# Opening of the trunk kernel reworked: load order, row statistics, layer-0 modulation and the first query products under one timeline

A Trainium2 kernel in Tile, reviewed for correctness before it was run.

## The reference

~~~python
import jax, jax.numpy as jnp
from jax import lax
import numpy as np
D_MODEL = 1024
BATCH = 1
SEQ = 1024
DEPTH = 2
GRID_W = 64
CTX_LEN = 256
HEAD_DIM = 64
N_Q_HEADS = 16
N_KV_HEADS = 4
Q_PER_KV = N_Q_HEADS // N_KV_HEADS
D_ATTN = N_Q_HEADS * HEAD_DIM
D_KV = N_KV_HEADS * HEAD_DIM
D_LRU = D_MODEL
LRU_BLOCKS = 16
LRU_BLOCK = D_LRU // LRU_BLOCKS
CONV_W = 4
CONV_PAD_LEFT = 2
LRU_C = 8.0
ROPE_THETA = 10000.0
Q_BLOCK = 128
EPS = 1e-6
D_IN = 2 * D_ATTN + 2 * D_KV + 2 * D_LRU + 2 * D_MODEL
kernel_name = "hybrid_gqa_rglru_dit_trunk"
def rmsnorm(u, g):
    u32 = u.astype(jnp.float32)
    y = u32 * lax.rsqrt(jnp.mean(u32 * u32, axis=-1, keepdims=True) + EPS)
    return (y * g.astype(jnp.float32)).astype(u.dtype)
def modulation(cond, w_mod, b_mod):
    m = jax.nn.silu(cond) @ w_mod + b_mod
    shift, scale, gate = jnp.split(m, 3, axis=-1)
    if cond.ndim == 2:
        shift, scale, gate = shift[:, None, :], scale[:, None, :], gate[:, None, :]
    return shift, scale, gate
def split_proj(p):
    sizes = (D_ATTN, D_KV, D_KV, D_ATTN, D_LRU, D_LRU, 2 * D_MODEL)
    points = [sum(sizes[:i + 1]) for i in range(len(sizes) - 1)]
    return jnp.split(p, points, axis=-1)
def axial_rope(u, rows, cols):
    half = HEAD_DIM // 2
    quarter = half // 2
    freqs = ROPE_THETA ** (-jnp.arange(quarter, dtype=jnp.float32) / quarter)
    def rot(seg, pos):
        ang = pos.astype(jnp.float32)[:, None] * freqs
        cos = jnp.cos(ang)[None, :, None, :]
        sin = jnp.sin(ang)[None, :, None, :]
        s = seg.astype(jnp.float32)
        s1, s2 = s[..., :quarter], s[..., quarter:]
        return jnp.concatenate([s1 * cos - s2 * sin, s2 * cos + s1 * sin], axis=-1)
    out = jnp.concatenate([rot(u[..., :half], rows), rot(u[..., half:], cols)], axis=-1)
    return out.astype(u.dtype)
def gqa(q, k, v):
    s = jnp.einsum('bqkgd,bskd->bkgqs', q, k).astype(jnp.float32)
    p = jax.nn.softmax(s, axis=-1).astype(v.dtype)
    return jnp.einsum('bkgqs,bskd->bqkgd', p, v)
def latent_attention(q, k_all, v_all):
    B, n = q.shape[0], q.shape[1]
    nb = n // Q_BLOCK
    qb = q.reshape(B, nb, Q_BLOCK, N_KV_HEADS, Q_PER_KV, HEAD_DIM).swapaxes(0, 1)
    o = lax.map(lambda qblk: gqa(qblk, k_all, v_all), qb)
    return o.swapaxes(0, 1).reshape(B, n, D_ATTN)
def centred_conv(u, w, b):
    n = u.shape[1]
    up = jnp.pad(u, ((0, 0), (CONV_PAD_LEFT, CONV_W - 1 - CONV_PAD_LEFT), (0, 0)))
    out = up[:, 0:n] * w[0]
    for j in range(1, CONV_W):
        out = out + up[:, j:j + n] * w[j]
    return out + b
def block_diag(u, w):
    ub = u.reshape(u.shape[:-1] + (LRU_BLOCKS, LRU_BLOCK))
    return jnp.einsum('bnhi,hij->bnhj', ub, w).reshape(u.shape)
def lru_coeffs(u, w_gates, b_gates, lam):
    u32 = u.astype(jnp.float32)
    r = jax.nn.sigmoid(block_diag(u32, w_gates[0].astype(jnp.float32)) + b_gates[0].astype(jnp.float32))
    i = jax.nn.sigmoid(block_diag(u32, w_gates[1].astype(jnp.float32)) + b_gates[1].astype(jnp.float32))
    log_a = -LRU_C * r * jax.nn.softplus(-lam.astype(jnp.float32))
    a = jnp.exp(log_a)
    b = jnp.sqrt(-jnp.expm1(2.0 * log_a)) * (i * u32)
    return a, b
def _scan_combine(left, right):
    a1, b1 = left
    a2, b2 = right
    return a1 * a2, a2 * b1 + b2
def linear_scan(a, b, h0, reverse):
    if h0 is not None:
        idx = -1 if reverse else 0
        b = b.at[:, idx].add(a[:, idx] * h0)
    _, h = lax.associative_scan(_scan_combine, (a, b), reverse=reverse, axis=1)
    return h
def lru_branch(u_ctx, u_lat, conv_w, conv_b, w_gates, b_gates, lam, need_ctx):
    uc = centred_conv(u_ctx, conv_w, conv_b)
    ul = centred_conv(u_lat, conv_w, conv_b)
    h_ctx_dirs, h_lat_dirs = [], []
    for d, rev in enumerate((False, True)):
        a_c, b_c = lru_coeffs(uc, w_gates[d], b_gates[d], lam[d])
        h_c = linear_scan(a_c, b_c, None, rev)
        h_end = h_c[:, 0] if rev else h_c[:, -1]
        a_l, b_l = lru_coeffs(ul, w_gates[d], b_gates[d], lam[d])
        h_lat_dirs.append(linear_scan(a_l, b_l, h_end, rev))
        h_ctx_dirs.append(h_c)
    y_lat = (h_lat_dirs[0] + h_lat_dirs[1]).astype(u_lat.dtype)
    y_ctx = (h_ctx_dirs[0] + h_ctx_dirs[1]).astype(u_ctx.dtype) if need_ctx else None
    return y_ctx, y_lat
def merge_branches(o_attn, g_attn, o_lru, g_lru, g_merge, w_a_out, w_b_out, w_out):
    ya = (o_attn * jax.nn.silu(g_attn)) @ w_a_out
    yb = (o_lru * jax.nn.silu(g_lru)) @ w_b_out
    gma, gmb = jnp.split(g_merge, 2, axis=-1)
    return (jax.nn.sigmoid(gma) * ya + jax.nn.sigmoid(gmb) * yb) @ w_out
def setup_inputs(seed: int = 0) -> dict:
    key = jax.random.key(seed)
    ks = jax.random.split(key, 20)
    def nrm(k, shape, s):
        return jax.random.normal(k, shape, jnp.float32) * s
    a0 = jax.random.uniform(ks[14], (DEPTH, 2, D_LRU), jnp.float32, minval=0.9, maxval=0.999)
    return {
        "x": nrm(ks[0], (BATCH, SEQ, D_MODEL), 1.0),
        "c": nrm(ks[1], (BATCH, D_MODEL), 1.0),
        "ctx": nrm(ks[2], (BATCH, CTX_LEN, D_MODEL), 1.0),
        "c_ctx": nrm(ks[3], (D_MODEL,), 1.0),
        "norm_g": 1.0 + nrm(ks[4], (DEPTH, D_MODEL), 0.05),
        "w_mod": nrm(ks[5], (DEPTH, D_MODEL, 3 * D_MODEL), 0.5 * D_MODEL ** -0.5),
        "b_mod": nrm(ks[6], (DEPTH, 3 * D_MODEL), 0.01),
        "w_in": nrm(ks[7], (DEPTH, D_MODEL, D_IN), D_MODEL ** -0.5),
        "q_norm_g": 1.0 + nrm(ks[8], (DEPTH, HEAD_DIM), 0.05),
        "k_norm_g": 1.0 + nrm(ks[9], (DEPTH, HEAD_DIM), 0.05),
        "conv_w": nrm(ks[10], (DEPTH, CONV_W, D_LRU), CONV_W ** -0.5),
        "conv_b": nrm(ks[11], (DEPTH, D_LRU), 0.01),
        "lru_gate_w": nrm(ks[12], (DEPTH, 2, 2, LRU_BLOCKS, LRU_BLOCK, LRU_BLOCK), LRU_BLOCK ** -0.5),
        "lru_gate_b": nrm(ks[13], (DEPTH, 2, 2, D_LRU), 0.01),
        "lru_lambda": jnp.log(a0) - jnp.log1p(-a0),
        "w_a_out": nrm(ks[15], (DEPTH, D_ATTN, D_MODEL), D_ATTN ** -0.5),
        "w_b_out": nrm(ks[16], (DEPTH, D_LRU, D_MODEL), D_LRU ** -0.5),
        "w_out": nrm(ks[17], (DEPTH, D_MODEL, D_MODEL), D_MODEL ** -0.5),
    }
def reference(x, c, ctx, c_ctx, norm_g, w_mod, b_mod, w_in, q_norm_g, k_norm_g, conv_w, conv_b,
              lru_gate_w, lru_gate_b, lru_lambda, w_a_out, w_b_out, w_out):
    B, n, _ = x.shape
    L = ctx.shape[1]
    ROWS = n // GRID_W
    rows = jnp.broadcast_to(jnp.arange(ROWS)[:, None], (ROWS, GRID_W)).reshape(-1)
    cols = jnp.broadcast_to(jnp.arange(GRID_W)[None, :], (ROWS, GRID_W)).reshape(-1)
    scale = HEAD_DIM ** -0.5
    for l in range(DEPTH):
        need_ctx = l < DEPTH - 1
        sh_l, sc_l, gt_l = modulation(c, w_mod[l], b_mod[l])
        sh_c, sc_c, gt_c = modulation(c_ctx, w_mod[l], b_mod[l])
        h_lat = rmsnorm(x, norm_g[l]) * (1.0 + sc_l) + sh_l
        h_ctx = rmsnorm(ctx, norm_g[l]) * (1.0 + sc_c) + sh_c
        q_l, k_l, v_l, ga_l, u_l, gb_l, gm_l = split_proj(h_lat @ w_in[l])
        q_c, k_c, v_c, ga_c, u_c, gb_c, gm_c = split_proj(h_ctx @ w_in[l])
        q_l = axial_rope(rmsnorm(q_l.reshape(B, n, N_Q_HEADS, HEAD_DIM), q_norm_g[l]), rows, cols) * scale
        k_l = axial_rope(rmsnorm(k_l.reshape(B, n, N_KV_HEADS, HEAD_DIM), k_norm_g[l]), rows, cols)
        v_l = v_l.reshape(B, n, N_KV_HEADS, HEAD_DIM)
        k_c = rmsnorm(k_c.reshape(B, L, N_KV_HEADS, HEAD_DIM), k_norm_g[l])
        v_c = v_c.reshape(B, L, N_KV_HEADS, HEAD_DIM)
        k_all = jnp.concatenate([k_c, k_l], axis=1)
        v_all = jnp.concatenate([v_c, v_l], axis=1)
        o_lat = latent_attention(q_l, k_all, v_all)
        lru_c, lru_l = lru_branch(u_c, u_l, conv_w[l], conv_b[l], lru_gate_w[l], lru_gate_b[l],
                                  lru_lambda[l], need_ctx)
        x = x + gt_l * merge_branches(o_lat, ga_l, lru_l, gb_l, gm_l, w_a_out[l], w_b_out[l], w_out[l])
        if need_ctx:
            q_c = rmsnorm(q_c.reshape(B, L, N_Q_HEADS, HEAD_DIM), q_norm_g[l]) * scale
            o_ctx = gqa(q_c.reshape(B, L, N_KV_HEADS, Q_PER_KV, HEAD_DIM), k_c, v_c).reshape(B, L, D_ATTN)
            ctx = ctx + gt_c * merge_branches(o_ctx, ga_c, lru_c, gb_c, gm_c, w_a_out[l], w_b_out[l], w_out[l])
    return x
_drawn_inputs = setup_inputs
def setup_inputs(seed=0):
    import zlib
    import numpy as np
    out = dict(_drawn_inputs(seed))
    spreads = {}
    factors = {'ctx': 6.576,
     'c_ctx': 3.161,
     'norm_g': 3.872,
     'b_mod': 5.01,
     'q_norm_g': 8.0,
     'k_norm_g': 8.0,
     'conv_b': 8.0,
     'lru_gate_b': 8.0}
    for name, (base, spread) in spreads.items():
        noise = np.random.default_rng([zlib.crc32(name.encode()), seed]).standard_normal(out[name].shape)
        drawn = base * np.exp(spread * noise) if base else spread * noise
        out[name] = __import__('jax').numpy.asarray(drawn.astype(out[name].dtype))
    for name, factor in factors.items():
        out[name] = (out[name] * factor).astype(out[name].dtype)
    return out
~~~

## The kernel before

This version passed the check below.

Parts that the change does not touch are left out, as marked.

~~~python
import heapq
import itertools
from contextlib import ExitStack
import numpy as np
import concourse.bass as bass
import concourse.tile as tile
from concourse import mybir
from concourse._compat import with_exitstack
import concourse._compat as _compat
def _warn_once_fixed(msg, *args, **kwargs):
    pass
_compat.warn_once_per_call_stack = _warn_once_fixed
_compat.log.warn_once_per_call_stack = _warn_once_fixed
try:
    import concourse.bass as _b
    _b.log.warn_once_per_call_stack = _warn_once_fixed
except Exception:
    pass
F32 = mybir.dt.float32
F32R = mybir.dt.float32r
AF = mybir.ActivationFunctionType
OP = mybir.AluOpType
AX = mybir.AxisListType
PSUM = bass.MemoryType.PSUM
DRAM = bass.MemoryType.DRAM
D = 1024
SEQ = 1024
CTX = 256
TOK = SEQ + CTX
DEPTH = 2
KT = 8
EPS = 1e-6
Q0, K0, V0, GA0, U0, GB0, GMA0, GMB0 = 0, 8, 10, 12, 20, 28, 36, 44
CH = {"L0": (256, 512), "L1": (768, 512), "C": (0, 256)}
PC = {}
# ... lines 36 to 40 left out
PW = _n
def r32(ap):
    return ap.bitcast(F32)
class Timeline:
    def __init__(self):
        self.now, self.n, self.heap, self.due, self.late = 0.0, 0, [], None, set()
    def at(self, delay, fn, late=False):
        self.n += 1
        base = self.now if self.due is None else self.due
        heapq.heappush(self.heap, (base + delay, self.n, fn))
        if late:
            self.late.add(self.n)
    def step(self):
        self.due, _, fn = heapq.heappop(self.heap)
        fn()
        self.due = None
    def pump(self):
        while self.heap and self.heap[0][0] <= self.now:
            self.step()
    def fill(self, gen):
        for _ in gen:
            self.pump()
    def drain(self, keep_late=False):
        kept = []
        while self.heap:
# ... lines 66 to 72 left out
def trunk_kernel(ctx: ExitStack, tc: tile.TileContext, xT, cc, par, wmod, win, wgate, wo,
                 rope_c, rope_s, out):
    nc = tc.nc
    V, S, G, DMA = nc.vector, nc.scalar, nc.gpsimd, nc.sync
    ctx.enter_context(tc.manual_schedule(engines={mybir.EngineType.PE}))
    tl = Timeline()
    const = ctx.enter_context(tc.tile_pool(name="const", bufs=1))
    wpool = ctx.enter_context(tc.tile_pool(name="wts", bufs=2))
    hpool = ctx.enter_context(tc.tile_pool(name="hid", bufs=1))
    ring = ctx.enter_context(tc.tile_pool(name="ring", bufs=1))
    psum = ctx.enter_context(tc.tile_pool(name="psum", bufs=1, space=PSUM))
    dram = ctx.enter_context(tc.tile_pool(name="scratch", bufs=1, space=DRAM))
    def ptile(tag, name):
        tag = "s" if tag == "g" else tag
        bufs = {"s": 6, "av": 2}[tag]
        return psum.tile([128, 512], F32, name=name, tag=tag, bufs=bufs)
    banks = {"order": ["g"], "i": 0}
    def use_banks(*tags):
        banks["order"], banks["i"] = tags, 0
    def gbank(name):
        banks["i"] += 1
        return ptile(banks["order"][banks["i"] % len(banks["order"])], name)
    def mix(name):
        return ring.tile([128, 1286], F32, name=name, tag="mix", bufs=4)
    def sm(name, dt=F32):
        return ring.tile([128, 512], dt, name=name, tag="sm", bufs=3)
    def mm(o, a, b, start, stop, cost=None):
        n = 1
        for d in b.shape[1:]:
# ... lines 102 to 112 left out
    par_sb = const.tile([128, DEPTH, PW], F32, name="par")
    gate_c, lam_c = PC["gate_b"][0], PC["lam"][0]
    DMA.dma_start(par_sb[:, :, 0:gate_c + 16], par[:, :, 0:gate_c + 16])
    cc_sb = const.tile([128, KT, 2], F32, name="cc")
    DMA.dma_start(cc_sb, cc)
    ones = const.tile([128, 1], F32, name="ones")
    V.memset(ones, 1.0)
    sel32 = const.tile([128, 32], F32, name="sel32")
# ... lines 121 to 123 left out
    ones32 = const.tile([128, 32], F32, name="ones32")
    V.memset(ones32, 1.0)
    ident = const.tile([128, 128], F32, name="ident")
# ... lines 127 to 129 left out
    sel4 = const.tile([128, 2], F32, name="sel4")
# ... lines 131 to 138 left out
    csp = const.tile([128, KT, 32], F32, name="csp")
    V.memset(csp, 0.0)
    V.tensor_scalar(csp[:, :, 0:2], cs, 0.5, None, op0=OP.mult)
    for l in range(DEPTH):
        gq8[l] = const.tile([128, 1], F32, name=f"gq8{l}")
# ... lines 144 to 150 left out
    def recurrent_consts(l):
        lam = p(l, "lam", 0, 16)
        t = sm("spt")[:, 0:96].rearrange("p (a b) -> p a b", a=6)
        V.tensor_scalar(t[:, 1], lam, -1.0, None, op0=OP.mult)
        V.tensor_max(t[:, 0], lam, t[:, 1])
        S.activation(t[:, 1], t[:, 0], AF.Exp, scale=-1.0)
        V.tensor_scalar(t[:, 2], t[:, 1], 2.0, None, op0=OP.add)
        V.reciprocal(t[:, 3], t[:, 2])
# ... lines 159 to 164 left out
        V.scalar_tensor_tensor(t[:, 4], t[:, 4], 2.0, t[:, 2], op0=OP.mult, op1=OP.mult)
        V.tensor_scalar(t[:, 5], lam, -1.0, 0.0, op0=OP.mult, op1=OP.max)
        V.tensor_add(t[:, 4], t[:, 4], t[:, 5])
        sp = const.tile([128, 2, 16], F32, name=f"sp{l}")
# ... lines 169 to 171 left out
        hb = const.tile([128, 32], F32, name=f"hgb{l}")
        V.tensor_scalar(hb, p(l, "gate_b", 0, 32), 0.5, None, op0=OP.mult)
        hgb[l] = hb
    def split(dst_hi, dst_lo, src, hi_eng="v", lo_eng="v"):
# ... lines 176 to 179 left out
        else:
            S.activation(dst_hi, src, AF.Copy)
        (V if lo_eng == "v" else G).tensor_sub(dst_lo, src, r32(dst_hi))
    def gm_order(l):
        rest = [o + t for t in range(8) for o in (GMB0, GMA0)]
        order, last = rest[:1], rest.pop()
        rest = rest[1:]
        for i in range(22):
            t = max(0, int((i - 1) / 2.44 + 0.49))
            if round(2.44 * t + 1) == i and t < 8:
                order.append(GA0 + t)
            else:
                order.append(rest.pop(0))
        assert not rest and len(order) == 23
        return order + [last]
    seq = []
    for l in range(DEPTH):
        seq += [win[l, Q0 + t] for t in range(8)] + [win[l, K0 + t] for t in range(2)]
        for t in range(8):
            seq += [win[l, U0 + t], win[l, GB0 + t]]
        seq += [win[l, o] for o in gm_order(l)]
        for half in range(2):
            for i in (1, 0, 2):
                seq += [wo[l, i, j] for j in range(8)]
    raws, ready, pos = {}, {}, [0]
    weng = ["a"]
    def w_load(i):
        if i < len(seq) and i not in raws:
            raws[i] = []
            for h in range(2):
                raw = wpool.tile([128, 4, 128], F32, name="wraw", tag="wraw", bufs=3)
                DMA.dma_start(raw.rearrange("p k n -> p (k n)"), seq[i][:, 512 * h:512 * h + 512])
                raws[i].append(raw)
    def w_split(i):
        if i < len(seq) and i not in ready:
            w_load(i)
            hi = wpool.tile([128, KT, 128], F32R, name="whi", tag="whi")
            lo = wpool.tile([128, KT, 128], F32R, name="wlo", tag="wlo")
            for h, raw in enumerate(raws[i]):
                split(hi[:, 4 * h:4 * h + 4], lo[:, 4 * h:4 * h + 4], raw, weng[0], "v")
            ready[i] = hi, lo
    def w_next():
        i = pos[0]
        pos[0] += 1
        w_split(i)
        return i, ready[i]
    def w_ahead(i):
        w_split(i + 1)
        tl.at(3.5, lambda: w_load(i + 2))
    def gemm(ps, w, h, n):
        hi, lo = w
        xh, xl = h
        for k in range(KT):
            mm(ps[:, :n], hi[:, k], xh[:, k, :n], k == 0, False)
            mm(ps[:, :n], hi[:, k], xl[:, k, :n], False, False)
            mm(ps[:, :n], lo[:, k], xh[:, k, :n], False, k == KT - 1)
            yield
    def gemm_tile(h, chs, evac):
        i, w = w_next()
        w_ahead(i)
        for c in chs:
            ps = gbank("gps")
            yield from gemm(ps, w, h[c], CH[c][1])
            evac(c, ps)
    mods = {}
    def mod_start(l):
        mods[l] = [const.tile([128, 24, 2], F32, name=f"m{l}"), None, None]
    def mod_done(l, i, n, ps):
        m = mods[l][0]
        V.tensor_add(m[:, i:i + n], ps[:, 0:2 * n].rearrange("p (j s) -> p j s", s=2),
                     p(l, "b_mod", i, n)[:, :, None].to_broadcast([128, n, 2]))
        if 8 <= i < 16:
            if mods[l][1] is None:
                mods[l][1] = const.tile([128, 8, 2], F32, name=f"ma{l}")
            V.scalar_tensor_tensor(mods[l][1][:, i - 8:i - 8 + n], m[:, i:i + n], 1.0,
                                   p(l, "norm_g", i - 8, n)[:, :, None].to_broadcast([128, n, 2]),
                                   op0=OP.add, op1=OP.mult)
        if i + n == 24:
            gt = mods[l][2] = const.tile([128, 8, 2], F32, name=f"mg{l}")
            V.tensor_scalar(gt, m[:, 16:24], 0.5, None, op0=OP.mult)
    def mod_half(ps, half, wm, n):
        for k in range(4):
            mm(ps[32 * k:32 * k + 32, :n], csp[:, 4 * half + k], wm[:, k], half == 0, half == 1, 0.215 * n / 512)
    def modulation(l, b, half, wm, box):
        if half == 0:
            box["ps"] = ptile("s", "modps")
        mod_half(box["ps"], half, wm, 512)
        tl.pump()
        if half == 1:
            mod_turn(l, 4 * b, 4, box["ps"], 1.0)
    def mod_turn(l, i, n, ps, wait):
        row = sm("mrow")
        S.activation(row[:, 0:n * 128], ps[:, 0:n * 128], AF.Copy)
        def turn():
            pt = ptile("s", "modpt")
            for j in range(n):
                mm(pt[:, 2 * j:2 * j + 2], row[:, j * 128:(j + 1) * 128], sel4, True, True, 0.2)
            mod_done(l, i, n, pt)
        tl.at(wait, turn)
    def modulation_side(l, blocks):
        for hb in [2 * b + i for b in blocks for i in range(2)]:
            wms = []
            for half in range(2):
                wm = mix("wm")[:, 0:1024].rearrange("p (k n) -> p k n", k=4)
                DMA.dma_start(wm, wmod[l, half * 512:half * 512 + 512, hb * 256:(hb + 1) * 256]
                              .rearrange("(k p) n -> p k n", p=128))
                wms.append(wm)
                for _ in range(3):
                    yield
            for _ in range(4):
                yield
            ps = ptile("av", "modps")
            for half in range(2):
                mod_half(ps, half, wms[half], 256)
            mod_turn(l, 2 * hb, 2, ps, 3.0)
            for _ in range(4):
                yield
    HS = {"L0": ("h0", "h1"), "L1": ("h2", "h3"), "C": ("c0", "c1")}
    H = {}
    def htile(tag, n):
        return hpool.tile([128, KT, n], F32R, name=tag, tag=tag, bufs=1)
    sqa = {}
    def sq_add(work, c, j, x):
        n = CH[c][1]
        if j == 0:
            sqa[c] = hpool.tile([128, 512], F32, name="sqa", tag=HS[c][0], bufs=1)
            S.activation(sqa[c][:, :n], x, AF.Square)
        else:
            sq = sm("sq")
            S.activation(sq[:, :n], x, AF.Square)
            V.tensor_add(sqa[c][:, :n], sqa[c][:, :n], sq[:, :n])
    def rsqrt_small(ss, scale, t):
        V.tensor_scalar(t[:, 1], ss, scale, EPS, op0=OP.mult, op1=OP.add)
        S.activation(t[:, 2], t[:, 1], AF.Sqrt)
        V.reciprocal(t[:, 3], t[:, 2])
# ... lines 315 to 317 left out
    def norm_chunk(l, c, xs, gap):
        off, n = CH[c]
        nt = n // 128
        st = 1 if c == "C" else 0
        box = {}
        def sums():
            box["ss"] = ptile("av", "ssn")
            for j in range(nt):
                mm(box["ss"][:, j:j + 1], sqa[c][:, j * 128:(j + 1) * 128], ones, True, True)
            t = const.tile([128, 4, 4], F32, name="rst", tag="rst", bufs=2)
            rsqrt_small(box["ss"][:, :nt], 1.0 / D, t[:, :, :nt])
            box["r"] = t
            tl.at(2.5, bcast)
        def bcast():
            box["rb"] = ptile("av", "rb")
            for j in range(nt):
                mm(box["rb"][:, j * 128:(j + 1) * 128],
                   box["r"][:, 0, j:j + 1].to_broadcast([128, 128]), ident, True, True)
            H[c] = htile(HS[c][0], n), htile(HS[c][1], n)
            for k in range(KT):
                tl.at(0.5 + k * gap, lambda k=k: make(k))
        def make(k):
            a, m = mods[l][1], mods[l][0]
            hi, lo = H[c]
            xn = sm("xn")
            V.scalar_tensor_tensor(xn[:, :n], xs[:, k, :n], a[:, k, st:st + 1], box["rb"][:, :n],
                                   op0=OP.mult, op1=OP.mult)
            S.activation(hi[:, k], xn[:, :n], AF.Identity, bias=m[:, k, st:st + 1])
            V.scalar_tensor_tensor(lo[:, k], xn[:, :n], m[:, k, st:st + 1], r32(hi[:, k]),
                                   op0=OP.add, op1=OP.subtract)
        return sums
    def dtile(l, name, shape):
        return dram.tile(shape, F32, name=f"{name}_{l}")
    def och_of(l):
        return ("L0", "L1") if l == DEPTH - 1 else ("L0", "C", "L1")
    ALL = ("L0", "C", "L1")
    class Group:
        def __init__(self, l, tiles, g, chs, store, name):
            self.l, self.tiles, self.g, self.chs, self.store = l, tiles, g, chs, store
            self.qg, self.work = {}, None
            self.parts, self.sq = [chs], {}
            self.o0 = 0 if "C" in chs else CTX
            self.n = TOK - self.o0
            self.rows = [dtile(l, f"{name}{t}", [2, 2, self.n]) for t in tiles]
        def evac(self, i, c, ps):
            off, n = CH[c]
            if i not in self.qg:
                self.qg[i] = mix("qg")
            S.activation(self.qg[i][:, off:off + n], ps[:, :n], AF.Copy, scale=self.g)
            part = next(p_ for p_ in self.parts if c in p_)
            o = min(CH[x][0] for x in part)
            if (i, o) not in self.sq:
                self.sq[i, o] = self.work().tile([128, TOK], F32, name="sqq", tag="sqq") if self.work else mix("sqq")
            S.activation(self.sq[i, o][:, off - o:off - o + n], ps[:, :n], AF.Square)
            if c == part[-1]:
                tl.at(7.0, lambda: self.sums(i, part, o))
        def sums(self, i, part, o):
            sq, w = self.sq.pop((i, o)), sum(CH[c][1] for c in part) // 4
            ss = ptile("av", "ssq")
            for x in range(4):
                mm(ss[32 * x:32 * x + 32, :w], sel32, sq[:, x * w:x * w + w], True, True, 0.05 + 0.43 * w / 1024)
            row = sm("qrow")
            S.activation(row[:, :w], ss[:, :w], AF.Copy)
            def put():
                for e in range(2):
                    dst = self.rows[i][0, e, o - self.o0:o - self.o0 + 4 * w]
                    DMA.dma_start(dst.rearrange("(x w) -> x w", x=4), row[e:128:32, :w])
            tl.at(1.2, put)
            if part is self.parts[-1]:
                tl.at(4.0, lambda: self.norm(i))
        def norm(self, i):
            nx = self.n // 64
            flat = [self.rows[i][x].rearrange("e n -> (e n)").rearrange("(p x) -> p x", p=128) for x in range(2)]
            ss = const.tile([128, 20], F32, name="ssc", tag="ssc", bufs=2)[:, :nx]
            DMA.dma_start(ss, flat[0])
            def root():
                t = const.tile([128, 4, 20], F32, name="rst", tag="rstq", bufs=2)[:, :, :nx]
                rsqrt_small(ss, 1.0 / 64, t)
                tl.at(2.6, lambda: DMA.dma_start(flat[1], t[:, 0]))
                d = 5.0
                for c in self.chs:
                    tl.at(d, lambda c=c: self.spread(i, c))
                    d += 1.6 if c == "C" else 3.2
            tl.at(2.5, root)
        def spread(self, i, c):
            off, n = CH[c]
            o = off - self.o0
            rb = self.work().tile([128, 512], F32, name="rb", tag="rb", bufs=3)
            for e in range(2):
                DMA.dma_start(rb[64 * e:64 * e + 64, :n],
                              self.rows[i][1, e:e + 1, o:o + n].to_broadcast([64, n]))
            tl.at(3.0, lambda: self.apply(i, c, rb))
        def apply(self, i, c, rb):
            work = self.work()
            off, n = CH[c]
            a = self.qg[i][:, off:off + n]
            if c != "C":
                o = off - CTX
                rc, rs = work.rope
                sh = work.tile([128, 512], F32, name="sh", tag="sh")
                V.stream_shuffle(sh, a, [(i_ + 16) % 32 for i_ in range(32)])
                t1 = work.tile([128, 512], F32, name="t1", tag="t1")
# ... lines 420 to 423 left out
            f = work.tile([128, 512], F32, name="qf", tag="qf")
            V.tensor_mul(f[:, :n], rb[:, :n], a[:, :n])
            hl = work.tile([128, 2, 512], F32R, name="qhl", tag="qhl")
            split(hl[:, 0, :n], hl[:, 1, :n], f[:, :n])
            self.store(self.tiles[i], c, hl)
        def products(self, i, chs, w):
            for c in chs:
                ps = gbank("qps")
                yield from gemm(ps, w, H[c], CH[c][1])
                self.evac(i, c, ps)
    LD = {}
    def layer_dram(l):
# ... lines 436 to 441 left out
        d["za"] = {(t, c): dtile(l, f"za{t}{c}", [128, CH[c][1]]) for t in range(8) for c in och}
        d["ls"] = {(t, c): dtile(l, f"ls{t}{c}", [4, 512] if c == "C" else [2, 4, 512]) for t in range(8) for c in och}
        d["l"] = {(t, c): dtile(l, f"l{t}{c}", [2, CH[c][1]]) for t in range(8) for c in och}
        d["gm"] = {(t, c): dtile(l, f"gm{t}{c}", [128, CH[c][1]]) for t in range(16) for c in och}
    def make_groups(l):
        d = LD[l]
        def store_k(t, c, hl):
            off, n = CH[c]
            DMA.dma_start(d["k"][t][:, :, off:off + n].rearrange("s p n -> p s n"), r32(hl[:, :, :n]))
        def store_q(t, c, hl):
            n = CH[c][1]
            DMA.dma_start(d["q"][t, c].rearrange("s p n -> p s n"), r32(hl[:, :, :n]))
        gs = [Group(l, (2 * i, 2 * i + 1), gq8[l], och_of(l), store_q, "rq") for i in range(4)]
        gs.append(Group(l, (0, 1), p(l, "kg"), ALL, store_k, "rk"))
        return gs
    def first_products(g):
        g.parts = [[c for c in g.chs if c != "L1"], ["L1"]]
        i0, w0 = w_next()
        w_split(i0 + 1)
        tl.at(3.5, lambda: w_load(i0 + 2))
        yield from g.products(0, [c for c in g.chs if c != "L1"], w0)
        i1, w1 = w_next()
        yield from g.products(1, [c for c in g.chs if c != "L1"], w1)
        yield "half"
        yield from g.products(0, ["L1"], w0)
        w_ahead(i1)
        yield from g.products(1, ["L1"], w1)
    for l in range(DEPTH):
        layer_dram(l)
    groups = make_groups(0)
    first = first_products(groups[0])
    def weave(a, b, rate):
        for i, x in enumerate(a):
            if i > 24 and int(i * rate) != int((i - 1) * rate):
                next(b, None)
            yield x
        yield from b
    def take_half(gen):
        for x in gen:
            if x == "half":
                return
            yield
    use_banks("g", "s")
    with tc.tile_pool(name="prep", bufs=1, reuse_waits="tile") as work:
        xs, arrive, scaled = {}, {}, set()
        mod_start(0)
        blocks = (0, 2, 1, 3)
        def load_x(c, k):
            off, n = CH[c]
            if c not in xs:
                xs[c] = work.tile([128, KT, n], F32, name="xs" + c)
            DMA.dma_start(xs[c][:, k:k + 4], xT[:, k:k + 4, off:off + n])
        def load_wm(i):
            wm = work.tile([128, 4, 512], F32, name="wm", tag="wm", bufs=4)
            r0, c0 = (i % 2) * 512, blocks[i // 2] * 512
            DMA.dma_start(wm, wmod[0, r0:r0 + 512, c0:c0 + 512].rearrange("(k p) n -> p k n", p=128))
            xs[i] = wm
        def scale_rows(c):
            n = CH[c][1]
            nt = n // 128
            box = {}
            def sums():
                for j in range(KT):
                    sq_add(work, c, j, xs[c][:, j])
                tl.at(5.0 if c != "C" else 3.5, sums2)
            def sums2():
                ss = ptile("av", "ssn")
                for j in range(nt):
                    mm(ss[:, j:j + 1], sqa[c][:, j * 128:(j + 1) * 128], ones, True, True)
                t = box["t"] = const.tile([128, 4, 4], F32, name="rst", tag="rst", bufs=2)
                rsqrt_small(ss[:, :nt], 1.0 / D, t[:, :, :nt])
                tl.at(2.5, bcast)
            def bcast():
                rb = ptile("av", "rb")
                for j in range(nt):
                    mm(rb[:, j * 128:(j + 1) * 128],
                       box["t"][:, 0, j:j + 1].to_broadcast([128, 128]), ident, True, True)
                for k in range(KT):
                    scaled.add(c)
                    if c == "L1":
                        tl.at(0.5 + 1.4 * k, lambda k=k: late(k, rb))
                    else:
                        V.tensor_mul(xs[c][:, k], xs[c][:, k], rb[:, :n])
            def late(k, rb):
                V.tensor_mul(xs[c][:, k], xs[c][:, k], rb[:, :n])
                modulate(c, k, 1)
            return sums
        def modulate(c, k0, nk=4):
            assert c in scaled
            n = CH[c][1]
            if k0 == 0:
                H[c] = htile(HS[c][0], n), htile(HS[c][1], n)
            hi, lo = H[c]
            st = 1 if c == "C" else 0
            a, m = mods[0][1], mods[0][0]
            for k in range(k0, k0 + nk):
                S.activation(hi[:, k], xs[c][:, k], AF.Identity, scale=a[:, k, st:st + 1], bias=m[:, k, st:st + 1])
                xn = mix("xn")[:, :n]
                V.tensor_scalar(xn, xs[c][:, k], a[:, k, st:st + 1], m[:, k, st:st + 1], op0=OP.mult, op1=OP.add)
                V.tensor_sub(lo[:, k], xn, r32(hi[:, k]))
        clock, tl.now = 2.5, 2.5
        for what in (0, 1, 2, "L0", 3, 4, 5, "C", 6, 7, "w", "L1"):
            if isinstance(what, int):
                clock += 3.3
                load_wm(what)
                arrive[what] = clock
            elif what == "w":
                w_split(0)
                clock += 1.9
            else:
                for k in (0, 4):
                    load_x(what, k)
                clock += 3.3 if what == "C" else 6.6
                arrive[what] = clock
                tl.n += 1
                heapq.heappush(tl.heap, (clock, tl.n, scale_rows(what)))
        box = {}
        for i in range(8):
            tl.now = max(tl.now, arrive[i])
            modulation(0, blocks[i // 2], i % 2, xs[i], box)
            if i == 5:
                tl.at(0.0, lambda: modulate("L0", 0))
        tl.at(1.0, lambda: modulate("C", 0))
        tl.at(1.2, lambda: modulate("L0", 4))
        tl.at(4.0, lambda: modulate("C", 4))
        tl.now += 2.0
        tl.fill(take_half(first))
        tl.drain()
    x_src = {c: (lambda j, c=c: xT[:, j, CH[c][0]:CH[c][0] + CH[c][1]]) for c in CH}
    for l in range(DEPTH):
        last = l == DEPTH - 1
        och = och_of(l)
        dd = LD[l]
        with tc.tile_pool(name="qk", bufs=2, reuse_waits="tile") as work:
            class Work:
                tile = staticmethod(work.tile)
            rc = work.tile([128, SEQ], F32, name="rc", bufs=1)
            DMA.dma_start(rc, rope_c)
            rs = work.tile([128, SEQ], F32, name="rs", bufs=1)
            DMA.dma_start(rs, rope_s)
            Work.rope = rc, rs
            for g in groups:
                g.work = lambda: Work
            wvh = work.tile([128, KT, 256], F32R, name="wvh", bufs=1)
            wvl = work.tile([128, KT, 256], F32R, name="wvl", bufs=1)
            def load_wv(i, k):
                wvr = sm("wvr")
                DMA.dma_start(wvr, win[l, V0 + i][:, 512 * k:512 * k + 512])
                cs_ = slice(i * 128, (i + 1) * 128)
                def f():
                    split(wvh[:, 4 * k:4 * k + 4, cs_], wvl[:, 4 * k:4 * k + 4, cs_],
                          wvr.rearrange("p (k n) -> p k n", k=4), "g", "v")
                tl.at(3.0, f)
            for i in range(2):
                for k in range(2):
                    tl.at(30.0 + 10.0 * (2 * i + k), lambda i=i, k=k: load_wv(i, k))
            if l == 0:
                tl.at(10.0, recurrent_params)
            tl.at(20.0, lambda: recurrent_consts(l))
            tl.fill(first)
            for g in groups[1:]:
                for i in range(2):
                    wi, w = w_next()
                    w_ahead(wi)
                    tl.fill(g.products(i, g.chs, w))
            def values():
                for tt in (2, 3, 4, 5, 0, 1, 6, 7, 8, 9):
                    c = "C" if tt < 2 else ("L0" if tt < 6 else "L1")
                    o = tt * 128 - CH[c][0]
                    xh, xl = H[c]
                    ps = gbank("vps")
                    for k in range(KT):
                        sh, sl = xh[:, k, o:o + 128], xl[:, k, o:o + 128]
                        mm(ps[:, :256], sh, wvh[:, k], k == 0, False)
                        mm(ps[:, :256], sh, wvl[:, k], False, False)
                        mm(ps[:, :256], sl, wvh[:, k], False, k == KT - 1)
                        if k % 2:
                            yield
                    st = work.tile([128, 4, 2, 64], F32R, name="vst", tag="vst")
                    pv = ps[:, :256].rearrange("p (h d) -> p h d", d=64)
                    S.activation(st[:, :, 0], pv, AF.Copy)
                    V.tensor_sub(st[:, :, 1], pv, r32(st[:, :, 0]))
                    DMA.dma_start(dd["v"][:, :, tt].rearrange("h p (s d) -> p h s d", s=2), r32(st))
            tl.fill(values())
            tl.drain()
        use_banks("g", "av")
        with tc.tile_pool(name="lru", bufs=1, reuse_waits="tile") as work:
            sp = sp4[l]
            class Lru:
                def __init__(self, t):
                    self.t, self.left = t, len(ALL)
                    self.gw = work.tile([128, 4, 64], F32, name="gw", bufs=2)
                    for h in (slice(0, 64), slice(64, 128)):
                        DMA.dma_start(self.gw[h], wgate[l, t][h, :, h])
                    self.up = mix("up")
                    G.memset(self.up[:, 0:2], 0.0)
                    G.memset(self.up[:, 258:261], 0.0)
                    G.memset(self.up[:, 1285:1286], 0.0)
                    self.g2 = None
                def wt(self, name, bufs=1, dt=F32):
                    return work.tile([128, TOK], dt, name=name, tag=name, bufs=bufs)
# ... lines 643 to 649 left out
                def conv(self):
                    t, up = self.t, self.up
                    cw = [p(l, "conv_w", j * 8 + t) for j in range(4)]
                    c0 = work.tile([128, 1283], F32, name="c0", tag="c0")
                    S.activation(c0, up[:, 0:1283], AF.Identity, scale=cw[0], bias=p(l, "conv_b", t))
                    V.scalar_tensor_tensor(c0, up[:, 1:1284], cw[1], c0, op0=OP.mult, op1=OP.add)
                    V.scalar_tensor_tensor(c0, up[:, 2:1285], cw[2], c0, op0=OP.mult, op1=OP.add)
# ... lines 657 to 662 left out
                    self.tg = [[self.wt(f"tr{d}"), self.wt(f"ti{d}", 2)] for d in range(2)]
                    self.todo = ["C", "L0", "L1"]
                    tl.at(20.0 if last else 24.0, self.gate)
                def exchange(self, a, b):
# ... lines 667 to 669 left out
                def gate(self):
                    c = self.todo.pop(0)
                    off, n = CH[c]
                    ps = [ptile("s", "gtps") for _ in range(4)]
                    for gi in range(2):
                        for h in range(2):
                            rows = slice(64 * h, 64 * h + 64)
                            for d in range(2):
                                o = 64 * (h ^ d)
                                mm(ps[2 * gi + d][o:o + 64, :n], self.gw[rows, 2 * d + gi], self.uc[rows, off:off + n],
                                   True, True, 0.03 + 0.245 * n / 512)
                    for gi in range(2):
                        for d in range(2):
                            dg = 2 * d + gi
                            S.activation(self.tg[d][gi][:, off:off + n], ps[2 * gi + d][:, :n], AF.Tanh, scale=0.5,
                                         bias=hgb[l][:, dg * 8 + self.t:dg * 8 + self.t + 1])
                    if self.todo:
# ... lines 687 to 689 left out
                def coeffs(self):
# ... lines 691 to 700 left out
                    def gated(d):
                        i = co[d][2]
                        V.scalar_tensor_tensor(i, i, 1.0, self.us if d else self.uc, op0=OP.add, op1=OP.mult)
                    def square(d):
                        b = co[d][1]
                        V.scalar_tensor_tensor(b, b, 1.0, self.tg[d][0], op0=OP.add, op1=OP.mult)
# ... lines 707 to 769 left out
        with tc.tile_pool(name="att", bufs=2, reuse_waits="tile") as work:
            kv = {}
            def load_kv(g):
                k1 = work.tile([128, TOK], F32R, name="k1", tag="k1")
                k2 = work.tile([128, TOK], F32R, name="k2", tag="k2")
# ... lines 775 to 779 left out
                v = work.tile([128, 10, 128], F32R, name="vv", tag="vv")
# ... lines 781 to 783 left out
            cnt = [0]
            def add(g, fn):
                cnt[0] += 1
                ev.append((g, cnt[0], fn))
            zt = {}
            class Unit:
# ... lines 790 to 807 left out
                def load(self):
                    qa = self.qa = work.tile([128, 512], F32R, name="qa", tag="qa", bufs=3)
                    qb = self.qb = work.tile([128, 512], F32R, name="qb", tag="qb", bufs=3)
# ... lines 811 to 817 left out
                    self.mp = work.tile([128, 4, 4], F32, name="mp", tag="mp", bufs=3)
# ... lines 819 to 824 left out
                def smax(self):
                    nb = 1 if self.e == 2 else 3
                    mz = work.tile([128, 4], F32, name="mz", tag="mz", bufs=3)
                    mr = work.tile([128, 4], F32R, name="mr", tag="mr", bufs=3)
# ... lines 829 to 836 left out
                def s2(self, kt):
# ... lines 838 to 842 left out
                    pf = work.tile([128, 512], F32, name="pf", tag="pf", bufs=3)
                    ph = work.tile([128, 512], F32R, name="ph", tag="ph", bufs=4)
                    pl = work.tile([128, 512], F32R, name="pl", tag="pl", bufs=4)
# ... lines 846 to 862 left out
                def acc_tile(self, x):
                    self.accs[x] = work.tile([128, 512], F32, name="acc", tag="acc", bufs=5)
                    return self.accs[x]
                def av(self, kt):
                    v = kv[self.t // 2][2]
                    if kt == 0:
# ... lines 869 to 871 left out
                    mm(self.o, v[:, kt], pl, False, kt == self.nkt - 1)
                def evac(self):
                    off, n = CH[self.c]
                    if self.t not in zt:
# ... lines 876 to 894 left out
                def recip(self):
# ... lines 896 to 898 left out
                    rq = const.tile([128, 40], F32, name="rq", tag="rq", bufs=2)
# ... lines 900 to 950 left out
        with tc.tile_pool(name="outp", bufs=1, reuse_waits="tile") as work:
            def load_z(src, c, hi, lo, pace=0.0):
                n = CH[c][1]
                def load(k):
# ... lines 955 to 963 left out
            def wtile(tag, n, dt=F32R):
                return work.tile([128, KT, n], dt, name=tag, tag=tag)
# ... lines 966 to 969 left out
            def halves(h, nxt):
                half = [c for c in (("L0", "C"), ("L1",))[h] if c in och]
                A = h == 0
# ... lines 973 to 983 left out
                m = {c: wtile({"C": "mC", "L0": "mL", "L1": "f"}[c], n[c], F32) for c in half}
                def parts(name):
                    t = mix(name)
                    return {c: t[:, 512 * i:512 * i + n[c]] for i, c in enumerate(half)}
# ... lines 988 to 992 left out
                for j in range(KT):
                    tg = gate_tiles(8 + j)
                    def evac(c, ps):
                        V.scalar_tensor_tensor(m[c][:, j], tg[c], 1.0, ps[:, :n[c]], op0=OP.add, op1=OP.mult)
                    yield from gemm_tile(zb, half, evac)
                za["C"] = za_load("C") if "C" in half else None
                mg = {}
                for c in half:
# ... lines 1001 to 1004 left out
                    else:
                        mc = work.tile([128, 2, KT, 256], F32R, name="mgC", tag="f")
                        mg[c] = mc[:, 0], mc[:, 1]
                def merge(j):
                    tg = gate_tiles(j)
                    def evac(c, ps):
                        V.scalar_tensor_tensor(tg[c], tg[c], 1.0, ps[:, :n[c]], op0=OP.add, op1=OP.mult)
                        V.tensor_add(tg[c], tg[c], m[c][:, j])
                        split(mg[c][0][:, j], mg[c][1][:, j], tg[c], "a", "v")
                    return evac
                def product(j, c, w, evac):
                    ps = gbank("gps")
                    yield from gemm(ps, w, za[c], n[c])
# ... lines 1018 to 1037 left out
                for j in range(KT):
                    xr = parts("xr")
                    for c in half:
                        DMA.dma_start(xr[c], x_src[c](j))
                    def evac(c, ps):
                        off = CH[c][0]
                        st = 1 if c == "C" else 0
# ... lines 1045 to 1118 left out
_NAMES = ["xT", "cc", "par", "wmod", "win", "wgate", "wo", "ropec", "ropes"]
def kernel(**inputs):
# ... lines 1121 to 1124 left out
    for name, a in zip(_NAMES, _layout(inputs)):
        a = np.ascontiguousarray(a)
        arrays[f"in_{name}_dram"] = a
        args.append(nc.dram_tensor(f"in_{name}_dram", a.shape, mybir.dt.from_np(a.dtype),
                                   kind="ExternalInput").ap())
    args.append(nc.dram_tensor("out_0_dram", (128, KT, SEQ), F32, kind="ExternalOutput").ap())
# ... lines 1131 to 1136 left out
~~~

## The change

The start of the kernel is rearranged so the tensor engine gets useful work sooner. Activations for L0 load first. Sums of squares accumulate directly in PSUM through matmuls against `ones`, and all opening work is driven from timeline events. The first two query tiles are computed on L0 in two K-halves, so the first half can run once shift and scale blocks 0 and 2 exist, while the other modulation weights are still arriving. C and L1 follow as their rows become ready.

~~~diff
--- before.py
+++ after.py
@@ -263,9 +263,8 @@
     def modulation(l, b, half, wm, box):
         if half == 0:
             box["ps"] = ptile("s", "modps")
         mod_half(box["ps"], half, wm, 512)
-        tl.pump()
         if half == 1:
             mod_turn(l, 4 * b, 4, box["ps"], 1.0)
     def mod_turn(l, i, n, ps, wait):
         row = sm("mrow")
@@ -468,105 +467,121 @@
         yield from g.products(1, ["L1"], w1)
     for l in range(DEPTH):
         layer_dram(l)
     groups = make_groups(0)
-    first = first_products(groups[0])
+    def opening_products(g):
+        g.parts = [[c for c in g.chs if c != "L1"], ["L1"]]
+        (_, w0), (i1, w1) = w_next(), w_next()
+        ps = [gbank("qps") for _ in range(2)]
+        for k0 in (0, 4):
+            for i, (hi, lo) in enumerate((w0, w1)):
+                xh, xl = H["L0"]
+                for k in range(k0, k0 + 4):
+                    mm(ps[i], hi[:, k], xh[:, k], k == 0, False)
+                    mm(ps[i], hi[:, k], xl[:, k], False, False)
+                    mm(ps[i], lo[:, k], xh[:, k], False, k == KT - 1)
+                    yield
+                if k0:
+                    g.evac(i, "L0", ps[i])
+            yield "more"
+        yield from g.products(0, ["C"], w0)
+        yield from g.products(1, ["C"], w1)
+        yield "more"
+        yield from g.products(0, ["L1"], w0)
+        w_ahead(i1)
+        yield from g.products(1, ["L1"], w1)
+    first = opening_products(groups[0])
     def weave(a, b, rate):
         for i, x in enumerate(a):
             if i > 24 and int(i * rate) != int((i - 1) * rate):
                 next(b, None)
             yield x
         yield from b
     def take_half(gen):
         for x in gen:
-            if x == "half":
+            if x in ("half", "more"):
                 return
             yield
     use_banks("g", "s")
     with tc.tile_pool(name="prep", bufs=1, reuse_waits="tile") as work:
-        xs, arrive, scaled = {}, {}, set()
+        xs, box = {}, {}
         mod_start(0)
         blocks = (0, 2, 1, 3)
-        def load_x(c, k):
+        def load_x(c):
             off, n = CH[c]
-            if c not in xs:
-                xs[c] = work.tile([128, KT, n], F32, name="xs" + c)
-            DMA.dma_start(xs[c][:, k:k + 4], xT[:, k:k + 4, off:off + n])
+            xs[c] = work.tile([128, KT, n], F32, name="xs" + c)
+            for k in (0, 4):
+                DMA.dma_start(xs[c][:, k:k + 4], xT[:, k:k + 4, off:off + n])
         def load_wm(i):
             wm = work.tile([128, 4, 512], F32, name="wm", tag="wm", bufs=4)
             r0, c0 = (i % 2) * 512, blocks[i // 2] * 512
             DMA.dma_start(wm, wmod[0, r0:r0 + 512, c0:c0 + 512].rearrange("(k p) n -> p k n", p=128))
             xs[i] = wm
-        def scale_rows(c):
+        def stats(c, made):
             n = CH[c][1]
             nt = n // 128
-            box = {}
-            def sums():
-                for j in range(KT):
-                    sq_add(work, c, j, xs[c][:, j])
-                tl.at(5.0 if c != "C" else 3.5, sums2)
-            def sums2():
-                ss = ptile("av", "ssn")
+            b = {}
+            def square(k):
+                sq = sm("sq")
+                S.activation(sq[:, :n], xs[c][:, k], AF.Square)
+                tl.at(1.2, lambda: add(k, sq))
+            def add(k, sq):
+                if k == 0:
+                    b["ss"] = ptile("av", "ssn")
                 for j in range(nt):
-                    mm(ss[:, j:j + 1], sqa[c][:, j * 128:(j + 1) * 128], ones, True, True)
-                t = box["t"] = const.tile([128, 4, 4], F32, name="rst", tag="rst", bufs=2)
-                rsqrt_small(ss[:, :nt], 1.0 / D, t[:, :, :nt])
-                tl.at(2.5, bcast)
+                    mm(b["ss"][:, j:j + 1], sq[:, j * 128:(j + 1) * 128], ones, k + j == 0, k == KT - 1 and j == nt - 1, 0.11)
+                if k == KT - 1:
+                    t = b["t"] = const.tile([128, 4, 4], F32, name="rst", tag="rst", bufs=2)
+                    rsqrt_small(b["ss"][:, :nt], 1.0 / D, t[:, :, :nt])
+                    tl.at(3.0, bcast)
             def bcast():
-                rb = ptile("av", "rb")
+                rb = b["rb"] = ptile("av", "rb")
                 for j in range(nt):
-                    mm(rb[:, j * 128:(j + 1) * 128],
-                       box["t"][:, 0, j:j + 1].to_broadcast([128, 128]), ident, True, True)
+                    mm(rb[:, j * 128:(j + 1) * 128], b["t"][:, 0, j:j + 1].to_broadcast([128, 128]), ident, True, True)
+                H[c] = htile(HS[c][0], n), htile(HS[c][1], n)
                 for k in range(KT):
-                    scaled.add(c)
-                    if c == "L1":
-                        tl.at(0.5 + 1.4 * k, lambda k=k: late(k, rb))
-                    else:
-                        V.tensor_mul(xs[c][:, k], xs[c][:, k], rb[:, :n])
-            def late(k, rb):
-                V.tensor_mul(xs[c][:, k], xs[c][:, k], rb[:, :n])
-                modulate(c, k, 1)
-            return sums
-        def modulate(c, k0, nk=4):
-            assert c in scaled
-            n = CH[c][1]
-            if k0 == 0:
-                H[c] = htile(HS[c][0], n), htile(HS[c][1], n)
-            hi, lo = H[c]
-            st = 1 if c == "C" else 0
-            a, m = mods[0][1], mods[0][0]
-            for k in range(k0, k0 + nk):
-                S.activation(hi[:, k], xs[c][:, k], AF.Identity, scale=a[:, k, st:st + 1], bias=m[:, k, st:st + 1])
-                xn = mix("xn")[:, :n]
-                V.tensor_scalar(xn, xs[c][:, k], a[:, k, st:st + 1], m[:, k, st:st + 1], op0=OP.mult, op1=OP.add)
-                V.tensor_sub(lo[:, k], xn, r32(hi[:, k]))
-        clock, tl.now = 2.5, 2.5
-        for what in (0, 1, 2, "L0", 3, 4, 5, "C", 6, 7, "w", "L1"):
+                    due(max(made(k), tl.due + 0.5 + 0.2 * k), lambda k=k: make(k))
+            def make(k):
+                a, m = mods[0][1], mods[0][0]
+                st = 1 if c == "C" else 0
+                hi, lo = H[c]
+                xn = sm("xn")
+                V.scalar_tensor_tensor(xn[:, :n], xs[c][:, k], a[:, k, st:st + 1], b["rb"][:, :n],
+                                       op0=OP.mult, op1=OP.mult)
+                S.activation(hi[:, k], xn[:, :n], AF.Identity, bias=m[:, k, st:st + 1])
+                V.scalar_tensor_tensor(lo[:, k], xn[:, :n], m[:, k, st:st + 1], r32(hi[:, k]),
+                                       op0=OP.add, op1=OP.subtract)
+            for k in range(KT):
+                tl.at((0.65 if n == 512 else 0.4) * k, lambda k=k: square(k))
+        def due(at, fn):
+            tl.n += 1
+            heapq.heappush(tl.heap, (at, tl.n, fn))
+        def mod(i):
+            modulation(0, blocks[i // 2], i % 2, xs[i], box)
+        made = {"L0": lambda k: (21.5 if k < 4 else 30.5) + 1.4 * k, "C": lambda k: 0.0, "L1": lambda k: 0.0}
+        clock = 2.5
+        for what in ("L0", 0, 1, 2, 3, "w", 4, 5, 6, 7, "C", "L1"):
             if isinstance(what, int):
-                clock += 3.3
                 load_wm(what)
-                arrive[what] = clock
+                clock += 2.7
+                due(clock, lambda i=what: mod(i))
             elif what == "w":
-                w_split(0)
-                clock += 1.9
+                w_load(0)
+                raws[1] = [mix("wraw")[:, 0:512].rearrange("p (k n) -> p k n", k=4) for _ in range(2)]
+                for h, raw in enumerate(raws[1]):
+                    DMA.dma_start(raw.rearrange("p k n -> p (k n)"), seq[1][:, 512 * h:512 * h + 512])
+                clock += 2.8
+                due(clock, lambda: (w_split(0), w_split(1)))
             else:
-                for k in (0, 4):
-                    load_x(what, k)
-                clock += 3.3 if what == "C" else 6.6
-                arrive[what] = clock
-                tl.n += 1
-                heapq.heappush(tl.heap, (clock, tl.n, scale_rows(what)))
-        box = {}
-        for i in range(8):
-            tl.now = max(tl.now, arrive[i])
-            modulation(0, blocks[i // 2], i % 2, xs[i], box)
-            if i == 5:
-                tl.at(0.0, lambda: modulate("L0", 0))
-        tl.at(1.0, lambda: modulate("C", 0))
-        tl.at(1.2, lambda: modulate("L0", 4))
-        tl.at(4.0, lambda: modulate("C", 4))
-        tl.now += 2.0
-        tl.fill(take_half(first))
+                load_x(what)
+                clock += 2.7 if what == "C" else 5.4
+                due(clock, lambda c=what: stats(c, made[c]))
+        for at in (23.5, 36.8, 46.0):
+            while tl.heap and tl.heap[0][0] <= at:
+                tl.now = max(tl.now, tl.heap[0][0])
+                tl.step()
+            tl.now = max(tl.now, at)
+            tl.fill(take_half(first))
         tl.drain()
     x_src = {c: (lambda j, c=c: xT[:, j, CH[c][0]:CH[c][0] + CH[c][1]]) for c in CH}
     for l in range(DEPTH):
         last = l == DEPTH - 1
~~~

## The check

The check is the build for the chip, then a run in the instruction-level simulator with its race detector on. The run must end, and the outputs must be finite and agree with the reference within bounds. The ways it can end:

A. it passes
B. a data race: two accesses to the same memory (SBUF, PSUM or DRAM) that nothing orders, a PSUM bank conflict among them
C. a semaphore race: a wait that different increments can meet, or an increment or clear that is not ordered with a wait and can change what the wait sees
D. deadlock or hang: instructions wait on each other for ever, whether the build finds the cycle, the simulator stops, or the run times out
E. NaN or inf turns up in an output or on the way
F. wrong values: finite, but they differ from the reference by more than the check allows
G. a read of memory that was never written or still holds another tile's data, or an access out of bounds
H. the build refuses the kernel: no space, an operand or instruction that the hardware rules do not allow, or a check of the builder such as low-precision accumulation
I. the chip stops the program with an error

## The review, before the run

PE is under `manual_schedule`, so its trace order is its execution order. A consumer traced before its producer gets no dependency on it. The old code guarded part of this with `assert c in scaled`; the new code relies only on timeline arithmetic.

**Order of `make(k)` against the opening products (least trusted).**
- `made["L0"]` places make(0..3) at 21.5, 22.9, 24.3, 25.7 and make(4..7) at 36.1, 37.5, 38.9, 40.3.
- The reader is `mm(ps[i], hi[:, k], xh[:, k], ...)`. It advances `tl.now` by 3c per k, and events run only at the `yield`.
- The default cost c is in omitted lines. The neighbouring `0.215 * n / 512`, and the skill's roughly 216 ns for N=512, suggest about 0.215.

First half, starting at 23.5:
- After k=1 the clock is 24.79, so mod(4) (+0.86) and make(2) are pumped.
- After k=2 it is about 26.3, so make(3) is pumped in time. This is safe, but only because mod(4) adds PE time.

Second half:
- C squares start at 35.0. Each C `add` costs 2 × 0.11 = 0.22. Adds 0 and 1 bring the clock to 36.82.
- After k=4: 37.465. Adds 2 and 3 raise it to 37.905, make(5) runs, and add 4 gives 38.125.
- After k=5: 38.77. Adds 5, 6 and 7 raise it to 39.43, and make(6) runs.
- After k=6: 40.075. make(7) is due at 40.3 and no other event is pending, so it is not traced.
- The i=0, k=7 matmuls then read `xh[:, 7]` and `xl[:, 7]` before any instruction has written them.

The order is right only if 36.82 + 1.32 + 9c ≥ 40.3, that is c ≥ 0.24. The `h0`/`h1` slots have no earlier contents, since `sqa` no longer uses `h0` in this phase. The read would therefore be of unwritten bytes. Tile i=1 reads after make(7) and is fine.

**`sm` ring, 3 slots.**
- C squares are 0.4 apart and consumed 1.2 later, so three are live, and a fourth tile (`xn` or the next square) waits for an add.
- xn4 waits for add 0, which PE runs before product k=4.
- xn5 waits for add 4 (37.8), which is pumped before product k=5. The margin is thin but there is no cycle.

**`mix`, 4 slots.** The two `raws[1]` tiles are consumed at 21.5. Then qg0, sq0, qg1 and sq1 take four slots, as before. Safe.

**`av`, 2 banks.** The order is ssL0, rbL0, ssC, ssL1 (41.6), rbC (42.0), rbL1. rbL0 ends with make(7) and ssC ends with its root. At most two are live.

**`s`, 6 banks.** Two open `qps` accumulators, one modulation tile and one `modpt` make four. Safe.

**Accumulation in `ss`.** Only `k + j == 0` starts. The Trainium skill's PSUM page says this clears the bits of the whole bank over the written quadrants, so the other columns first overwrite and then add. No other group shares that bank. Safe.

**Weights.** `w_split(0)` and `w_split(1)` run at 21.5, before `w_next`. `w_ahead(1)` takes a `whi` slot only after w0's last product. `w_load(1)` sees `raws[1]` and does not reload.

**Modulation.** Blocks 0 and 2 finish at the turn due 19.7, before make(0). Blocks 1 and 3 finish at 33.3, before make(4). Removing `tl.pump()` avoids a nested step that would clear `tl.due`.

**Group bookkeeping.** Part `[L0, C]` has o=0 and w=192. L0 fills 256:768 and C fills 0:256 before `sums`. C and L1 are fully made before their products.

**Numerics.** `make` has the same form as `norm_chunk`, with the same eps and root.

Chances: A 0.31, B 0.02, C 0.01, D 0.06, E 0.20, F 0.03, G 0.34, H 0.02, I 0.01.

Forecast: G

## The result

The version read memory that it had not written, or went out of bounds.

~~~text
RuntimeError: Attempt to read data for sbuf tensor h0_520 (id: 44) accessed memory that's uninitialized
~~~

## The repair

A later version passed the same check. Against the failing version:

~~~diff
--- before.py
+++ after.py
@@ -551,19 +551,19 @@
                 V.scalar_tensor_tensor(lo[:, k], xn[:, :n], m[:, k, st:st + 1], r32(hi[:, k]),
                                        op0=OP.add, op1=OP.subtract)
             for k in range(KT):
                 tl.at((0.65 if n == 512 else 0.4) * k, lambda k=k: square(k))
         def due(at, fn):
             tl.n += 1
             heapq.heappush(tl.heap, (at, tl.n, fn))
         def mod(i):
             modulation(0, blocks[i // 2], i % 2, xs[i], box)
-        made = {"L0": lambda k: (21.5 if k < 4 else 30.5) + 1.4 * k, "C": lambda k: 0.0, "L1": lambda k: 0.0}
+        made = {"L0": lambda k: 21.0 + 0.6 * k if k < 4 else 30.8 + 0.7 * k, "C": lambda k: 0.0, "L1": lambda k: 0.0}
         clock = 2.5
         for what in ("L0", 0, 1, 2, 3, "w", 4, 5, 6, 7, "C", "L1"):
             if isinstance(what, int):
                 load_wm(what)
                 clock += 2.7
                 due(clock, lambda i=what: mod(i))
             elif what == "w":
                 w_load(0)
                 raws[1] = [mix("wraw")[:, 0:512].rearrange("p (k n) -> p k n", k=4) for _ in range(2)]
~~~

## Why

The fault is the schedule in `made = {"L0": lambda k: (21.5 if k < 4 else 30.5) + 1.4 * k, ...}`, set against the start times in `for at in (23.5, 36.8, 46.0):`. `opening_products` reads `xh[:, k]` and `xl[:, k]` of L0 while some `make(k)` events are still in the heap. PE runs in the order of the trace. A matmul traced before the write of its operand has nothing to wait for, and the later write can only be ordered after it.

For L0, `make(0..3)` are due at 21.5, 22.9, 24.3 and 25.7, and `make(4..7)` at 36.1, 37.5, 38.9 and 40.3. The outer loop runs events only up to each start time. While the products of a half are traced, events run only when `tl.fill` pumps after a yield, once `tl.now` has moved past them. Two makes of the first half and three of the second therefore depend on the products advancing the clock fast enough.

Take about 0.215 per product matmul; the default cost in `mm` is in omitted lines. The second half then goes as follows.

- C's squares start at 35.0. Its adds are due from 36.2 in steps of 0.4 and cost 0.22 each. Two of them run before the start, so the clock stands at 36.82.
- After k=4 the clock is 37.465. Three adds bring it to 38.125, and `make(5)` runs.
- After k=5 it is 38.77. The last three adds bring it to 39.43, and `make(6)` runs.
- After k=6 it is 40.075. `make(7)`, due at 40.3, does not run.

The first matmul for i=0, k=7 is `mm(ps[i], hi[:, k], xh[:, k], k == 0, False)`. It reads the last column block of L0's hi tile before any instruction writes it.

The hi tile carries the tag `h0` through `HS["L0"]`, and the tool names `h0_520`. The `xh` matmul precedes the `xl` matmul, so `h0` is met before `h1`. The tag had no earlier user in the changed opening: `sqa`, which shared it, is no longer made there. Hence "uninitialized".

The repair changes one line, to `21.0 + 0.6 * k if k < 4 else 30.8 + 0.7 * k`. The makes now fall at 21.0, 21.6, 22.2 and 22.8, all before 23.5, and at 33.6, 34.3, 35.0 and 35.7, all before 36.8. The outer loop therefore traces every make of a half before that half's first product, whatever a matmul is taken to cost. Modulation still comes first: the last turn for blocks 0 and 2 is due at 19.7, and the last for blocks 1 and 3 at 33.3. This is a cure, since the write now precedes the read and the later version passed. The PSUM sums of squares, the extra weight buffers, the split of K into halves and the removed `tl.pump()` are unchanged by the repair, and the later version passed with them.

The evidence does not settle which trip read the unwritten bytes. The message gives no column, the default cost is not visible, and the repair moved both halves at once. On this arithmetic the second half fails for any cost below 0.24, and the first half only below about 0.15.

## On a chip

It would do harm on a chip too: PE would multiply whatever bytes lay in that part of the `h0` slot, and the first query tile for L0 would in general be wrong. The proper write comes later in the trace and cannot help. This rests on the order in the code; no run on a chip is shown.

## The review in hindsight

The forecast was right, and so was the cause, though the message does not confirm which slice was read. The deciding step was to treat trace order as execution order and then advance the clock product by product against the heap, ending in "make(7) is due at 40.3" with the clock at 40.075. It also named the margin, "c ≥ 0.24", and why the slot held nothing before.

One phrase is loose: "no other event is pending". C's `bcast` at 42.0 and L1's `stats` at 40.4 are pending; they are merely not yet due, so the result stands. A shorter route needed no cost at all: five of the eight due times lie after the start of the half that reads them, which already shows that the order hangs on an estimate.

## What to carry to other kernels

Where an engine is scheduled by hand in trace order, an estimated time that decides when a producer is traced is a matter of correctness, not only of speed. When such a change moves start or due times, list every producer's due time beside the start of its first consumer. Require each to be traced before that start, instead of relying on the consumers' estimated cost to advance the clock. Do this for every slice of a tile, because one late slice is enough.
